# Per-slot column skews for the `ha` and `wa` SBUF arenas that back the activation pool and the weight pool

A Trainium2 kernel in Tile, reviewed for correctness before it was run.

## The reference

~~~python
import math
import jax, jax.numpy as jnp
from jax import lax
import numpy as np
D_MODEL = 1024
BATCH = 1
SEQ = 512
DEPTH = 1
DEC_BATCH = 1
DEC_SEQ = 1024
PAST_LEN = 128
GDN_HEADS = 4
GDN_DK = 128
GDN_DV = 128
GDN_CONV = 5
GDN_CHUNK = 64
GDN_Q_W = GDN_HEADS * GDN_DK
GDN_V_W = GDN_HEADS * GDN_DV
GDN_QKV_W = 2 * GDN_Q_W + GDN_V_W
HG_HEADS = 4
HG_DK = 128
HG_DV = 128
HG_CHUNK = 16
HG_K_W = HG_HEADS * HG_DK
HG_V_W = HG_HEADS * HG_DV
D_FF = -(-8 * D_MODEL // (3 * 256)) * 256
NORM_EPS = 1e-6
IN_SIZES = (GDN_QKV_W, GDN_V_W, 2 * GDN_HEADS, 2 * GDN_HEADS, HG_K_W, 2 * HG_K_W, HG_V_W, HG_V_W, 2 * D_MODEL)
IN_WIDTH = sum(IN_SIZES)
IN_SPLITS = [sum(IN_SIZES[:i + 1]) for i in range(len(IN_SIZES) - 1)]
kernel_name = 'hybrid_gdn_hgrn2_bidir_encoder'
def rms_norm(x, w):
    xf = x.astype(jnp.float32)
    y = xf * lax.rsqrt(jnp.mean(xf * xf, axis=-1, keepdims=True) + NORM_EPS)
    return (y * w.astype(jnp.float32)).astype(x.dtype)
def l2norm(x):
    return x * lax.rsqrt(jnp.sum(x * x, axis=-1, keepdims=True) + NORM_EPS)
def centred_dwconv(x, w):
    k = w.shape[0]
    return lax.conv_general_dilated(x, w[:, None, :].astype(x.dtype), window_strides=(1,),
                                    padding=[(k // 2, k // 2)],
                                    dimension_numbers=('NWC', 'WIO', 'NWC'),
                                    feature_group_count=x.shape[-1])
def to_heads(t, n_heads):
    b, l, _ = t.shape
    return t.reshape(b, l, n_heads, -1).transpose(0, 2, 1, 3)
def flip_seq(t):
    return jnp.flip(t, axis=2)
def gated_delta_chunked(q, k, v, g, beta):
    b_, h_, l_, dk = q.shape
    dv = v.shape[-1]
    c = GDN_CHUNK
    n = l_ // c
    q = q.reshape(b_, h_, n, c, dk)
    k = k.reshape(b_, h_, n, c, dk)
    v = v.reshape(b_, h_, n, c, dv)
    g = g.reshape(b_, h_, n, c)
    beta = beta.reshape(b_, h_, n, c)
    cum = jnp.cumsum(g, axis=-1)
    causal = jnp.tril(jnp.ones((c, c), bool))
    strict = jnp.tril(jnp.ones((c, c), bool), -1)
    decay = jnp.exp(jnp.where(causal, cum[..., :, None] - cum[..., None, :], -jnp.inf))
    kb = k * beta[..., None]
    a_mat = jnp.where(strict, jnp.einsum('bhncd,bhnsd->bhncs', kb, k) * decay, 0.0)
    rhs = jnp.concatenate([v * beta[..., None], kb * jnp.exp(cum)[..., None]], axis=-1)
    sol = lax.linalg.triangular_solve(a_mat, rhs, left_side=True, lower=True, unit_diagonal=True)
    u, w = sol[..., :dv], sol[..., dv:]
    qk = jnp.einsum('bhncd,bhnsd->bhncs', q, k) * decay
    q_dec = q * jnp.exp(cum)[..., None]
    k_dec = k * jnp.exp(cum[..., -1:] - cum)[..., None]
    last = jnp.exp(cum[..., -1])
    def step(s, inp):
        qk_n, qd_n, kd_n, u_n, w_n, last_n = inp
        v_new = u_n - jnp.einsum('bhcd,bhde->bhce', w_n, s)
        o = jnp.einsum('bhcd,bhde->bhce', qd_n, s) + jnp.einsum('bhcs,bhse->bhce', qk_n, v_new)
        s = s * last_n[..., None, None] + jnp.einsum('bhcd,bhce->bhde', kd_n, v_new)
        return s, o
    xs = (jnp.moveaxis(qk, 2, 0), jnp.moveaxis(q_dec, 2, 0), jnp.moveaxis(k_dec, 2, 0),
          jnp.moveaxis(u, 2, 0), jnp.moveaxis(w, 2, 0), jnp.moveaxis(last, 2, 0))
    s0 = jnp.zeros((b_, h_, dk, dv), q.dtype)
    _, o = lax.scan(step, s0, xs)
    return jnp.moveaxis(o, 0, 2).reshape(b_, h_, l_, dv)
def gla_chunked(q, k, v, logf):
    b_, h_, l_, dk = q.shape
    dv = v.shape[-1]
    c = HG_CHUNK
    n = l_ // c
    q = q.reshape(b_, h_, n, c, dk)
    k = k.reshape(b_, h_, n, c, dk)
    logf = logf.reshape(b_, h_, n, c, dk)
    v = v.reshape(b_, h_, n, c, dv)
    cum = jnp.cumsum(logf, axis=3)
    q_dec = q * jnp.exp(cum)
    k_inv = k * jnp.exp(-cum)
    k_dec = k * jnp.exp(cum[..., -1:, :] - cum)
    last = jnp.exp(cum[..., -1, :])
    causal = jnp.tril(jnp.ones((c, c), bool))
    attn = jnp.where(causal, jnp.einsum('bhncd,bhnsd->bhncs', q_dec, k_inv), 0.0)
    o_intra = jnp.einsum('bhncs,bhnse->bhnce', attn, v)
    def step(s, inp):
        qd_n, kd_n, v_n, last_n = inp
        o = jnp.einsum('bhcd,bhde->bhce', qd_n, s)
        s = s * last_n[..., None] + jnp.einsum('bhcd,bhce->bhde', kd_n, v_n)
        return s, o
    xs = (jnp.moveaxis(q_dec, 2, 0), jnp.moveaxis(k_dec, 2, 0), jnp.moveaxis(v, 2, 0), jnp.moveaxis(last, 2, 0))
    s0 = jnp.zeros((b_, h_, dk, dv), q.dtype)
    _, o_inter = lax.scan(step, s0, xs)
    return (o_intra + jnp.moveaxis(o_inter, 0, 2)).reshape(b_, h_, l_, dv)
def hybrid_layer(x, w_in, conv_w, a_log, dt_bias, gdn_norm_w, lb, hg_norm_w, w_br_gdn, w_br_hg, w_out,
                 n_pre_mix, n_post_mix, n_pre_ffn, n_post_ffn, w_gate, w_up, w_down):
    bsz, seqlen, _ = x.shape
    f32 = jnp.float32
    h = rms_norm(x, n_pre_mix)
    proj = h @ w_in
    qkv_g, z_g, a_g, b_g, q_h, f_h, i_h, g_h, gate_raw = jnp.split(proj, IN_SPLITS, axis=-1)
    qkv = jax.nn.silu(centred_dwconv(qkv_g, conv_w).astype(f32))
    q, k, v = jnp.split(qkv, [GDN_Q_W, 2 * GDN_Q_W], axis=-1)
    q = l2norm(to_heads(q, GDN_HEADS)) * (GDN_DK ** -0.5)
    k = l2norm(to_heads(k, GDN_HEADS))
    v = to_heads(v, GDN_HEADS)
    a = a_g.astype(f32).reshape(bsz, seqlen, 2, GDN_HEADS)
    g = -jnp.exp(a_log.astype(f32)) * jax.nn.softplus(a + dt_bias.astype(f32))
    g = jnp.transpose(g, (2, 0, 3, 1))
    beta = jnp.transpose(jax.nn.sigmoid(b_g.astype(f32).reshape(bsz, seqlen, 2, GDN_HEADS)), (2, 0, 3, 1))
    o_a = gated_delta_chunked(q, k, v, g[0], beta[0]) + flip_seq(
        gated_delta_chunked(flip_seq(q), flip_seq(k), flip_seq(v), flip_seq(g[1]), flip_seq(beta[1])))
    o_a = o_a.transpose(0, 2, 1, 3)
    o_a = rms_norm(o_a, gdn_norm_w) * jax.nn.silu(z_g.astype(f32).reshape(bsz, seqlen, GDN_HEADS, GDN_DV))
    y_a = o_a.reshape(bsz, seqlen, GDN_V_W).astype(x.dtype) @ w_br_gdn
    qh = to_heads(jax.nn.silu(q_h.astype(f32)), HG_HEADS) * (HG_DK ** -0.5)
    lbf = lb.astype(f32)
    f = lbf + (1.0 - lbf) * jax.nn.sigmoid(f_h.astype(f32).reshape(bsz, seqlen, 2, HG_K_W))
    logf = jnp.transpose(jnp.log(f).reshape(bsz, seqlen, 2, HG_HEADS, HG_DK), (2, 0, 3, 1, 4))
    kh = jnp.transpose((1.0 - f).reshape(bsz, seqlen, 2, HG_HEADS, HG_DK), (2, 0, 3, 1, 4))
    ih = to_heads(i_h.astype(f32), HG_HEADS)
    o_b = gla_chunked(qh, kh[0], ih, logf[0]) + flip_seq(
        gla_chunked(flip_seq(qh), flip_seq(kh[1]), flip_seq(ih), flip_seq(logf[1])))
    o_b = o_b.transpose(0, 2, 1, 3)
    o_b = rms_norm(o_b, hg_norm_w) * jax.nn.silu(g_h.astype(f32).reshape(bsz, seqlen, HG_HEADS, HG_DV))
    y_b = o_b.reshape(bsz, seqlen, HG_V_W).astype(x.dtype) @ w_br_hg
    gates = jax.nn.sigmoid(gate_raw.astype(f32)).reshape(bsz, seqlen, 2, D_MODEL)
    merged = (gates[:, :, 0] * y_a.astype(f32) + gates[:, :, 1] * y_b.astype(f32)).astype(x.dtype)
    x = x + rms_norm(merged @ w_out, n_post_mix)
    h2 = rms_norm(x, n_pre_ffn)
    ff = (jax.nn.silu(h2 @ w_gate) * (h2 @ w_up)) @ w_down
    return x + rms_norm(ff, n_post_ffn)
def setup_inputs(seed: int = 0) -> dict:
    key = jax.random.key(seed)
    ks = jax.random.split(key, 24)
    f32 = jnp.float32
    def nrm(k, shape, fan_in):
        return jax.random.normal(k, shape, f32) * (fan_in ** -0.5)
    def gain(k, shape):
        return 1.0 + 0.05 * jax.random.normal(k, shape, f32)
    dt = jnp.exp(jax.random.uniform(ks[5], (DEPTH, 2, GDN_HEADS), f32, math.log(1e-3), math.log(1e-1)))
    return {
        'x_prompt': jax.random.normal(ks[0], (BATCH, SEQ, D_MODEL), f32),
        'x_sample': jax.random.normal(ks[1], (DEC_BATCH, DEC_SEQ, D_MODEL), f32),
        'w_in': nrm(ks[2], (DEPTH, D_MODEL, IN_WIDTH), D_MODEL),
        'conv_w': nrm(ks[3], (DEPTH, GDN_CONV, GDN_QKV_W), GDN_CONV),
        'gdn_a_log': jnp.log(jax.random.uniform(ks[4], (DEPTH, 2, GDN_HEADS), f32, 1.0, 16.0)),
        'gdn_dt_bias': dt + jnp.log(-jnp.expm1(-dt)),
        'gdn_norm_w': gain(ks[6], (DEPTH, GDN_DV)),
        'hgrn_lb_logits': 0.5 * jax.random.normal(ks[7], (DEPTH, 2, HG_K_W), f32),
        'hgrn_norm_w': gain(ks[8], (DEPTH, HG_DV)),
        'w_branch_gdn': nrm(ks[9], (DEPTH, GDN_V_W, D_MODEL), GDN_V_W),
        'w_branch_hgrn': nrm(ks[10], (DEPTH, HG_V_W, D_MODEL), HG_V_W),
        'w_out': nrm(ks[11], (DEPTH, D_MODEL, D_MODEL), D_MODEL),
        'norm_pre_mix': gain(ks[12], (DEPTH, D_MODEL)),
        'norm_post_mix': gain(ks[13], (DEPTH, D_MODEL)),
        'norm_pre_ffn': gain(ks[14], (DEPTH, D_MODEL)),
        'norm_post_ffn': gain(ks[15], (DEPTH, D_MODEL)),
        'w_ffn_gate': nrm(ks[16], (DEPTH, D_MODEL, D_FF), D_MODEL),
        'w_ffn_up': nrm(ks[17], (DEPTH, D_MODEL, D_FF), D_MODEL),
        'w_ffn_down': nrm(ks[18], (DEPTH, D_FF, D_MODEL), D_FF),
    }
def reference(x_prompt, x_sample, w_in, conv_w, gdn_a_log, gdn_dt_bias, gdn_norm_w, hgrn_lb_logits,
              hgrn_norm_w, w_branch_gdn, w_branch_hgrn, w_out, norm_pre_mix, norm_post_mix,
              norm_pre_ffn, norm_post_ffn, w_ffn_gate, w_ffn_up, w_ffn_down):
    lb_sm = jax.nn.softmax(hgrn_lb_logits.astype(jnp.float32), axis=0)
    lb_all = jnp.cumsum(lb_sm, axis=0) - lb_sm[0:1]
    y_prompt = x_prompt
    y_sample = x_sample
    for l in range(DEPTH):
        layer_params = (w_in[l], conv_w[l], gdn_a_log[l], gdn_dt_bias[l], gdn_norm_w[l], lb_all[l],
                        hgrn_norm_w[l], w_branch_gdn[l], w_branch_hgrn[l], w_out[l], norm_pre_mix[l],
                        norm_post_mix[l], norm_pre_ffn[l], norm_post_ffn[l], w_ffn_gate[l], w_ffn_up[l],
                        w_ffn_down[l])
        y_prompt = hybrid_layer(y_prompt, *layer_params)
        y_sample = hybrid_layer(y_sample, *layer_params)
    return (y_prompt, y_sample)
_drawn_inputs = setup_inputs
def setup_inputs(seed=0):
    import zlib
    import numpy as np
    out = dict(_drawn_inputs(seed))
    spreads = {}
    factors = {}
    for name, (base, spread) in spreads.items():
        noise = np.random.default_rng([zlib.crc32(name.encode()), seed]).standard_normal(out[name].shape)
        drawn = base * np.exp(spread * noise) if base else spread * noise
        out[name] = __import__('jax').numpy.asarray(drawn.astype(out[name].dtype))
    for name, factor in factors.items():
        out[name] = (out[name] * factor).astype(out[name].dtype)
    return out
~~~

## The kernel before

This version passed the check below.

Parts that the change does not touch are left out, as marked.

~~~python
import heapq
from contextlib import ExitStack, contextmanager
import numpy as np
import concourse.bacc as bacc
import concourse.bass as bass
import concourse.tile as tile
from concourse import mybir
from concourse._compat import with_exitstack
from concourse.bass_utils import run_bass_kernel_spmd
F32 = mybir.dt.float32
F32R = mybir.dt.float32r
I32 = mybir.dt.int32
AF = mybir.ActivationFunctionType
ALU = mybir.AluOpType
PSUM = bass.MemoryType.PSUM
DRAM = bass.MemoryType.DRAM
P = 128
D = 1024
KD = D // P
HEADS = 4
DFF = 2816
NFF = DFF // P
EPS = 1e-6
NEG = -1e30
TB = 512
SEQS = ((0, 1), (1, 2))
NBLK = 3
NTOK = NBLK * TB
C_Z, C_A, C_QH, C_FH, C_IH, C_GH, C_GATE, C_AB = 1536, 2048, 2064, 2576, 3600, 4112, 4624, 6672
QSCALE = 128.0 ** -0.5
TBUFS = 8
NW = 6
NH = NFF // 2
MIXER = ("ones", "offd", "m_all", "m_b", "mbd")
RBUFS = 1
WBUFS = (2, 2, 2)
HOLD = ((3, 2, 1, 2), (2, 2, 2, 2))
MSTEP = (24, 28)
PAIR = False
SKEW = 48
URGENT = 100
PO = False
NVEC = 88
AHEAD = {0: 6672, 1: 1536, 3: 2064, 7: 4112 - 512}
TOKENS, NORMED = 14.0, 30.0
QSQ = P * EPS ** 0.5
EPSQ = P * EPS * EPS
class Op:
    __slots__ = ("idx", "eng", "meth", "args", "kw", "occ", "dur", "tiles", "need", "succ", "rel", "prio", "form", "unit",
                 "asked", "port", "part")
class VT:
    __slots__ = ("name", "pool", "cols", "dtype", "log", "ops", "left", "at", "fin", "use", "shape", "units")
class Seg:
    def __init__(self, name, count, opens=None, closes=None, waits=(), under=()):
        self.name, self.count, self.opens, self.closes = name, count, opens, closes
        self.waits, self.under = waits, under
class Pool:
    def __init__(self, name, count, width, kind="SB", segs=None, pairs=0):
        self.segs = segs or [Seg(name, count)]
        self.name, self.width, self.kind, self.pairs = name, width, kind, pairs
        self.count = sum(s.count for s in self.segs)
        self.tiles = []
        self.queue = []
    def begin(self, nops, cuts):
        self.who = [None] * self.count
        self.fin = [{} for _ in range(self.count)]
        self.when = [0.0] * self.count
        self.load = np.zeros(nops + 1, dtype=np.int64)
        self.live = {k: sum(v.ops[-1].idx < c for v in self.tiles) for k, c in cuts.items()}
        self.cuts = cuts
        cap = np.zeros(nops + 1, dtype=np.int64)
        low = 0
        for s in self.segs:
            s.low = low
            low += s.count
            s.a = cuts.get(s.opens, 0)
            s.b = cuts.get(s.closes, nops + 1)
            cap[s.a:s.b] += s.count
        for v in self.tiles:
            self.load[v.ops[0].idx:v.ops[-1].idx + 1] += v.units
        assert int((self.load - cap).max()) <= 0, (self.name, (self.load - cap).max(), (self.load - cap).argmax())
        self.load -= cap
        past = [v.ops[0].idx for v in self.tiles if v.ops[-1].idx >= min(s.b for s in self.segs)]
        self.mixed = min(past) if past else nops + 1
    def take(self, v, front):
        a, z = v.ops[0].idx, v.ops[-1].idx
        n = v.units
        if a > front and int(self.load[front:a].max()) + n > 0:
            return None
        segs = []
        for s in self.segs:
            if a >= s.a and z < s.b and not any(p.live[c] for p, c in s.waits):
                segs.append(s)
        short = [s for s in segs if s.closes]
        if short and z >= self.mixed:
            segs = short + [s for s in segs if not s.closes and s.opens is None and a >= s.a and short[0].opens]
        best = None
        whole = 0
        for s in segs:
            for i in range(s.low, s.low + s.count - n + 1, n):
                if all(w is None for w in self.who[i:i + n]):
                    t = max(self.when[i:i + n])
                    if n == 1 and self.pairs:
                        split = i ^ 1 >= self.count or self.who[i ^ 1] is None
                        whole += split
                        t = (split, t)
                    else:
                        t = (0, t)
                    if z >= self.mixed:
                        t = (segs.index(s),) + t
                    if best is None or t < best[0]:
                        best = (t, i, s)
        if best is None:
            return None
        if n == 1 and self.pairs and best[0][-2] and whole < 2 * self.pairs and a > front:
            return None
        i, s = best[1:]
        self.load[front:max(a, front)] += n
        for k in range(i, i + n):
            self.who[k] = v
        v.at = i
        fins = [self.fin[k] for k in range(i, i + n)]
        for p, b, e in s.under:
            fins += p.fin[b:e]
        return fins
    def give(self, v):
        for k in range(v.at, v.at + v.units):
            self.who[k] = None
            self.fin[k] = v.fin
            self.when[k] = max(v.fin.values())
        for k, c in self.cuts.items():
            if v.ops[-1].idx < c:
                self.live[k] -= 1
        self.load[:v.ops[-1].idx + 1] -= v.units
class Tape:
    LAT = {("ACT", "PE"): 54, ("DVE", "PE"): 55, ("PE", "POOL"): 61, ("DVE", "POOL"): 86, ("ACT", "POOL"): 77,
           ("POOL", "POOL"): 78}
    TAIL = {"ACT": 95, "DVE": 75, "POOL": 40}
    LANES = 8
    SWITCH = 110
    FULL = (P, P)
    ENTER = 55
    NEAR = 300
    GROUP = 4
    AHEAD = 500
    RATE = 260.0
    SLACK = {"sync": 600, "vector": 100, "scalar": 100, "gpsimd": 100, "tensor": 100}
    class Eng:
        def __init__(self, tape, name):
            self.tape, self.name = tape, name
        def __getattr__(self, meth):
            def call(*args, **kw):
                return self.tape.add(self.name, meth, args, kw)
            return call
    ENGS = {"tensor": "PE", "vector": "DVE", "scalar": "ACT", "gpsimd": "POOL", "sync": "SP"}
    def __init__(self, nc):
        self.nc = nc
        self.fake = bacc.Bacc("TRN2", target_bir_lowering=False, num_devices=1)
        for n in self.ENGS:
            setattr(self, n, Tape.Eng(self, n))
        self.ops = []
        self.vts = {}
        self.pools = {}
        self.masks = {}
        self.cuts = {}
        self.count = 0
        self.part = (0, False)
        self.shift = 0
    def apart(self, pairs=False):
        self.part = (self.part[0] + 1, pairs)
    @contextmanager
    def sooner(self, n):
        self.shift += n
        yield
        self.shift -= n
    def cut(self, name):
        self.cuts[name] = len(self.ops)
    def tile(self, pool, shape, dtype, name):
        self.count += 1
        v = VT()
        v.name = "v%d_%s" % (self.count, name)
        cols = 1
        for n in shape[1:]:
            cols *= n
        v.pool, v.cols, v.dtype, v.shape = pool, cols, dtype, shape
        v.units = 1 if pool.kind != "SB" else -(-cols // pool.width)
        v.log, v.ops, v.at = [], [], None
        self.vts[v.name] = v
        return self.fake.dram_tensor(v.name, shape, dtype, kind="Internal").ap()
    def foot(self, ap, v):
        if v.pool.kind == bass.MemoryType.DRAM:
            lo = hi = ap.offset
            for s, n in ap.ap:
                hi += s * (n - 1)
            return lo, hi + 1, 1
        dims = [tuple(x) for x in ap.ap]
        (s0, n0), rest = dims[0], dims[1:]
        p0, off = divmod(ap.offset, v.cols)
        assert n0 == 1 or s0 == v.cols, (v.name, dims)
        key = (tuple(rest), off)
        m = self.masks.get(key)
        if m is None:
            m = 1 << off
            for s, n in rest:
                if s == 0 or n == 1:
                    continue
                done = 1
                base = m
                while done < n:
                    k = min(done, n - done)
                    m |= m << (s * k) if k == done else 0
                    if k != done:
                        part = base
                        for i in range(done, n):
                            m |= part << (s * i)
                        done = n
                    else:
                        done *= 2
            self.masks[key] = m
        return p0, p0 + n0, m
    @staticmethod
    def free_size(ap):
        n = 1
        for s in ap.shape[1:]:
            n *= s
        return n
    @staticmethod
    def row(a, b):
        r = 1 << 30
        for x in (a, b):
            k = 1
            for s, n in reversed([tuple(d) for d in x.ap]):
                if n > 1 and s != k:
                    break
                k *= n
            r = min(r, k)
        return max(1, r)
    def cost(self, o, out, ins, scal):
        e, m = o.eng, o.meth
        n = self.free_size(out)
        def psum(a):
            v = self.vts.get(a.tensor.name)
            return v is not None and v.pool.kind == bass.MemoryType.PSUM
        if m == "dma_start":
            vo = self.vts.get(out.tensor.name)
# ... lines 246 to 570 left out
class Plan:
    FIXED = {"PE": 0.0, "DVE": 0.06, "ACT": 0.19, "POOL": 0.12}
    RATE = {"DVE": 1.05e-3, "ACT": 0.68e-3, "POOL": 2.2e-3}
# ... lines 574 to 620 left out
    def tile(self, pool, shape, dtype, name, tag, bufs):
        t = pool.tile(shape, dtype, name=name, tag=tag, bufs=bufs)
# ... lines 623 to 670 left out
def layer(ctx, tc, x_p, x_s, w_out, n_post_mix, n_post_ffn, w_down, vec, xt_p, xt_s, w_in, w_br, w_gate, w_up,
# ... lines 672 to 725 left out
    def split(hi, lo, raw, eng=None):
        act(hi, raw, AF.Copy)
        tt(lo, raw, hi.bitcast(F32), ALU.subtract, eng)
    hpool, wpool = Pool("h", 4, KD * TB), Pool("w", NW, 1024)
    big = Pool("big", 0, TB + 4, segs=[
        Seg("la", 36, closes="ops"), Seg("ba", 16),
        Seg("xa", 10, "ring", "down", [(wpool, "ring")], [(wpool, 0, NW)]),
        Seg("da", 42, "down", None, [(hpool, "down")], [(hpool, 0, 4)])], pairs=3)
    big.segs[3].waits.append((big, "down"))
    big.segs[3].under.append((big, 52, 62))
# ... lines 736 to 740 left out
    class Space:
        def __init__(self, name, pool=None, kind="SB"):
            self.name, self.pool, self.kind = name, pool, kind
        def tile(self, shape, dtype, name=None, tag=None, bufs=1):
# ... lines 745 to 750 left out
            elif p is None:
# ... lines 752 to 757 left out
                p = small[key]
                assert p.kind != "SB" or n <= p.width
            return nc.tile(p, shape, dtype, name or tag)
    const, dram = Space("const"), Space("dram", None, bass.MemoryType.DRAM)
    psm = psx = Space("ps", bank)
    hp, wraw, wsp, xp = Space("hp", hpool), Space("wraw"), Space("wsp", wpool), Space("xp", xpool)
    gp, op, q2, sp2 = [Space(n) for n in ("gp", "op", "q2", "sp2")]
    fp, q3, s3 = [Space(n) for n in ("fp", "q3", "s3")]
    rp, tp, sp, hgp = [Space(n) for n in ("rp", "tp", "sp", "hgp")]
    h3, fr, xpp = [Space(n) for n in ("h3", "fr", "xpp")]
    def ctile(shape, name, dtype=F32):
        return const.tile(shape, dtype, name=name, tag=name)
# ... lines 770 to 774 left out
    ones_r = nc.tile(rpool, [P, P], F32R, "ones_r")
# ... lines 776 to 798 left out
    o_sc = dram.tile([8, NBLK, P, TB], F32, name="o_sc")
    g_sc = dram.tile([16, NBLK, P, TB], F32, name="g_sc")
    x2_sc = dram.tile([NTOK, D], F32, name="x2_sc")
# ... lines 802 to 812 left out
    def h_tiles():
        return [pl.tile(hp, [P, KD, TB], F32R, n, n, 2) for n in ("h_hi", "h_lo")]
    def px():
        return pl.tile(psx, [P, TB], F32, "px", "px", 5)
    def pm():
        return pl.tile(psm, [P, TB], F32, "pm", "pm", 3)
    def t4(ap):
        return ap.rearrange("p (t c) -> p t c", c=P)
    def rstd_of(pool, ss, scale, tag):
        v = pool.tile([P, 1], F32, name=tag + "v", tag="rs_v", bufs=4)
        y = pool.tile([P, 1], F32, name=tag + "y", tag="rs_y", bufs=4)
        u = pool.tile([P, 1], F32, name=tag + "u", tag="rs_u", bufs=4)
# ... lines 825 to 831 left out
    def raw_w():
        return pl.tile(wraw, [P, 1024], F32, "raw", "raw", WBUFS[0])
    def whl():
        return [pl.tile(wsp, [P, 1024], F32R, n, n, WBUFS[i]) for i, n in enumerate(("whi", "wlo"), 1)]
# ... lines 836 to 848 left out
    def col_sums(ps, v):
        hl = pl.tile(wsp, [P, 1024], F32R, "whl", "whl", 6)
# ... lines 851 to 854 left out
    def gt_(tag, bufs):
        return pl.tile(gp, [P, TB], F32, tag, tag, bufs)
    def ht_(tag, bufs):
        return pl.tile(hgp, [P, TB], F32, tag, tag, bufs)
    def pad_():
        return pl.tile(gp, [P, TB + 4], F32, "pad", "pad", 4)
    def wf_(name):
        return pl.tile(gp, [P, 1032], F32, name, "wf", 2)
    def blk(name):
        return pl.tile(tp, [P, TB + 4], F32, name, "t", TBUFS)[:, 0:TB]
    def sblk(name):
        return pl.tile(tp, [P, P], F32, name, "ts", 6)
# ... lines 867 to 941 left out
    def rstd_row(blk_):
        ss, v, y, u = [sp.tile([P, 4], F32, name=n, tag=n, bufs=2) for n in ("ss4", "v4", "y4", "u4")]
        for t in range(4):
            xs = pl.tile(gp, [P, D], F32, "xw", "xw", 4)
# ... lines 946 to 1061 left out
    def ab_part(q):
# ... lines 1063 to 1087 left out
        cr_sc = dram.tile([8, 1024], F32, name="cr_sc", tag="cr_sc", bufs=2)
# ... lines 1089 to 1091 left out
        cols = rp.tile([P, 8, 4, 4], F32, name="cols", tag="cols")
# ... lines 1093 to 1098 left out
        nbc = rp.tile([P, 8, 2, 4], F32, name="nbc", tag="nbc")
        nec = rp.tile([P, 8, 2, 4], F32, name="nec", tag="nec")
# ... lines 1101 to 1132 left out
    def inverse(n_i, u_sc, w_sc, inv_end, mkey):
        R = P // n_i
        nr = 32 // R
        iu = wf_("iu")[:, 0:1024].rearrange("p (a b) -> p a b", b=32)
        iw = gp.tile([P, 512], F32, name="iw", tag="iw")[:, 0:nr * 32].rearrange("p (a b) -> p a b", b=32)
        itmp = gp.tile([P, 136], F32, name="itmp", tag="itmp")
# ... lines 1139 to 1158 left out
    def gdn_in(q, h, out):
# ... lines 1160 to 1163 left out
        for b in range(nb):
            for d in range(2):
# ... lines 1166 to 1173 left out
                vc = sp.tile([P, 4], F32, name="vc", tag="vc", bufs=8)
# ... lines 1175 to 1242 left out
    def gdn_mix(q, h, gi):
        nb, nt, ni, n_i = q.nb, q.nt, q.ni, q.n_i
        kT, ktok, vtok, Dm, vcs = gi[1], gi["ktok"], gi["vtok"], gi["D"], gi["vc"]
        u_sc = dram.tile([64, 1024], F32, name="u_sc", tag="u_sc", bufs=4)
        w_sc = dram.tile([64, 1024], F32, name="w_sc", tag="w_sc", bufs=4)
        U = [pl.tile(gp, [P, 1024], F32, "us", "us", 2)[:, 0:nb * TB] for _ in range(2)]
# ... lines 1249 to 1267 left out
        U = [t4(u) for u in U]
# ... lines 1269 to 1277 left out
        for b in range(nb):
# ... lines 1279 to 1282 left out
            for d in range(2):
# ... lines 1284 to 1286 left out
                el = sp.tile([P, 4], F32, name="el", tag="el", bufs=8)
# ... lines 1288 to 1302 left out
        def merges():
# ... lines 1304 to 1317 left out
            if nb == 1:
                wf = wf_("wfb")
                W = [t4(wf[:, d * TB:(d + 1) * TB]) for d in range(2)]
            else:
                W = [t4(wf_("wfb")[:, 0:nb * TB]) for d in range(2)]
            V = pl.tile(tp, [P, TB], F32, "vf", "vf", 1)[:, 0:n8 * 64].rearrange("p (t c) -> p t c", c=64)
# ... lines 1324 to 1363 left out
        for step in range(nt):
# ... lines 1365 to 1396 left out
            for d, tg, b, t, tsl in pos:
                if step < nt - 1:
                    pu = px()
                    mm(pu[:, 0:P], ktok[b][:, tsl], vks[d])
                    sn = pl.tile(tp, [P, P], F32, "sn", "sn%d" % d, 2)
# ... lines 1402 to 1564 left out
    def hg_pre(h, out, b, d, part):
# ... lines 1566 to 1572 left out
        cx = pl.tile(tp, [P, TB + 4], F32, "cx", "t", TBUFS).rearrange("p (t c) -> p t c", c=129)
# ... lines 1574 to 1615 left out
        et = sp.tile([P, 4], F32, name="et", tag="et", bufs=8)
# ... lines 1617 to 1676 left out
    def open_p2():
        npm = op.tile([P, D], F32, name="npm")
        dma(npm, n_post_mix.to_broadcast([P, D]))
        P2["npm"] = npm
    def p2_load(b):
        q2 = P2["q"]
        o_hi, o_lo = P2["o", b] = h_tiles()
        for k in range(8):
            orw = q2.tile([P, TB], F32, name="orw", tag="orw", bufs=3)
            dma(orw, o_sc[k, b])
            split(o_hi[:, k, :], o_lo[:, k, :], orw)
    def p2_branch(*bs):
# ... lines 1689 to 1691 left out
        else:
            for b in bs:
                P2["m", b] = [q2.tile([P, 2, TB], F32, name="mt", tag="mt", bufs=8) for _ in range(4)]
# ... lines 1695 to 1704 left out
        for c, z, b in todo:
# ... lines 1706 to 1710 left out
            gt = q2.tile([P, TB], F32, name="gt", tag="gt", bufs=3)
# ... lines 1712 to 1728 left out
    wo_sc = [dram.tile([4, P, D], F32, name="wo_sc%d" % i) for i in range(2)]
    def out_right(j):
        b1, b2 = [gp.tile([P, D], F32, name="wo", tag="wo", bufs=2) for _ in range(2)]
# ... lines 1732 to 1740 left out
    def p2_both():
        q2 = P2["q"]
        ys = [q2.tile([P, D], F32, name="ym", tag="ym", bufs=5) for _ in range(8)]
# ... lines 1744 to 1747 left out
        sums = [q2.tile([P, 2, TB], F32, name="s1m", tag="s1m", bufs=2) for _ in range(2)]
        L = {}
        def left(p, i, v):
            if p not in L:
                L[p] = pl.tile(hp, [P, KD * TB], F32R, "lm", "lm", 2).rearrange("p (s i k m) -> p s i k m", s=2, i=2, k=2)
# ... lines 1753 to 1825 left out
    def p2_out(b, side):
        q2 = P2["q"]
        m_hi, m_lo = P2["m"]
        ys = [q2.tile([P, D], F32, name="ym", tag="ym", bufs=5) for _ in range(4)]
# ... lines 1830 to 1853 left out
    def p2_norm(b):
# ... lines 1855 to 1857 left out
        def first(t):
# ... lines 1859 to 1862 left out
            else:
                xts[t] = q2.tile([P, D], F32, name="xt2_", tag="xt2_", bufs=2)
                dma(xts[t], x_rows(tg))
            junk = q2.tile([P, D], F32, name="junk2", tag="junk2", bufs=1)
            ss = sq.tile([P, 1], F32, name="ss2", tag="ss2", bufs=4)
# ... lines 1868 to 1870 left out
        def second(t):
# ... lines 1872 to 1875 left out
            junk = q2.tile([P, D], F32, name="junk2", tag="junk2", bufs=1)
            ss = sq.tile([P, 1], F32, name="ss2", tag="ss2", bufs=4)
# ... lines 1878 to 1889 left out
    def x2_norm(tg, i):
        xt = h3.tile([P, TB], F32, name="xt3", tag="xt3", bufs=4)
# ... lines 1892 to 1897 left out
    def x2_cols(xt, i):
# ... lines 1899 to 1901 left out
        hg = h3.tile([P, TB], F32, name="hgn", tag="hgn", bufs=2)
# ... lines 1903 to 1932 left out
    def hops():
        for p in range(7):
            hop[p] = pl.tile(hp if p in (2, 3) else xp, [P, 2, 4, TB], F32R, "hop", "hop", 7)
# ... lines 1936 to 1989 left out
    for t in range(4):
        xt = xpp.tile([P, D], F32, name="xp2", tag="xp2", bufs=4)
# ... lines 1992 to 1996 left out
    a_sc = [[dram.tile([NH, P, n * 2 * P], F32, name="a%d_sc%d" % (n, p)) for p in range(7)] for n in (2, 1)]
    t_sc = [dram.tile([NH, P, D], F32, name="t_sc%d" % p) for p in range(2)]
# ... lines 1999 to 2002 left out
    def spill(j, z, fs):
        s1 = fr.tile([P, TB // (z + 1)], F32, name="s1", tag="s1", bufs=2)
        quarters(s1, *fs, lambda p, v: dma(a_sc[z][p][j], v), nc.gpsimd)
    def alone(j):
        h_hi, h_lo = h2[0]
        fs = []
        for f in (j, j + NH):
            pss = []
            for w in (w_gate, w_up):
                wh, wl = get_w(w[f], KD, P)
                pz = px()
                for k in range(KD):
                    mm3(pz, wh[:, k, :], wl[:, k, :], h_hi[:, k, :], h_lo[:, k, :], k == 0, k == KD - 1)
                pss.append(pz)
                step()
            s = fr.tile([P, TB], F32, name="s3", tag="s3", bufs=2)
            swish(s, pss[0])
            tt(s, pss[0], s, ALU.mult)
            tt(s, pss[1], s, ALU.mult)
            fs.append(s)
        half = [slice(z * 2 * P, (z + 1) * 2 * P) for z in range(2)]
        spill(j, 1, [fs[0][:, half[0]], fs[1][:, half[0]], fs[0][:, half[1]], fs[1][:, half[1]]])
    ring = []
    def seven(w, j):
        a = []
        for f in (j, j + NH):
            raw = raw_w()
            dma(raw, w[f])
            a += [raw[:, 0:TB], raw[:, TB:2 * TB]]
        c11, c12, c21, c22 = [fr.tile([P, TB], F32, name="c_", tag="c_", bufs=8) for _ in range(4)]
        def use(p, v):
            if ring:
                t = ring.pop(0)
                ring.append(t)
            else:
                t = pl.tile(wsp, [P, 1024], F32R, "whl", "whl", 6)
            hl = [t[:, z * TB:(z + 1) * TB] for z in range(2)]
            split(*hl, v)
            wh, wl = [x.rearrange("p (k m) -> p k m", m=P) for x in hl]
            x = hop[p]
            ps = px()
            for k in range(4):
                mm3(ps, wh[:, k, :], wl[:, k, :], x[:, 0, k, :], x[:, 1, k, :], k == 0, k == 3)
            if p == 0:
                copy(c11, ps)
            elif p == 5:
                tt(c12, c11, ps, ALU.add)
            elif p == 6:
                tt(c21, c12, ps, ALU.add)
            elif p == 4:
                tt(c22, c21, ps, ALU.add)
                tt(c12, c12, ps, ALU.add)
            else:
                c = {1: c11, 3: c21, 2: c12}[p]
                tt(c, c, ps, ALU.add)
        quarters(fr.tile([P, TB], F32, name="s1w", tag="s1w", bufs=1), *a, use, nc.gpsimd)
        return c11, c12, c21, c22
    def right(j):
        b1, b2 = [fr.tile([P, D], F32, name="wd", tag="wd", bufs=2) for _ in range(2)]
        dma(b1, w_down[j * P:(j + 1) * P, :])
        dma(b2, w_down[(j + NH) * P:(j + NH + 1) * P, :])
        (b11, b12), (b21, b22) = [(b[:, 0:TB], b[:, TB:D]) for b in (b1, b2)]
        tt(b11, b12, b11, ALU.subtract, nc.gpsimd)
        tt(b12, b22, b12, ALU.subtract, nc.gpsimd)
        tt(b22, b22, b11, ALU.subtract, nc.gpsimd)
        tt(b21, b21, b22, ALU.subtract, nc.gpsimd)
        dma(t_sc[0][j], b1)
        dma(t_sc[1][j], b2)
    def both(j):
        fs = seven(w_gate, j)
        for c in fs:
            t = fr.tile([P, TB], F32, name="s3", tag="s3", bufs=2)
            swish(t, c)
            tt(c, c, t, ALU.mult)
        for c, u in zip(fs, seven(w_up, j)):
            tt(c, c, u, ALU.mult)
        f11, f12, f21, f22 = fs
        spill(j, 0, [f11, f21, f12, f22])
    def x2_tile(tg):
        xt = q3.tile([P, D], F32, name="xt4", tag="xt4", bufs=5)
        dma(xt, x2_sc[tg * P:(tg + 1) * P, :])
        return xt
    def finish(tg, ac, s2):
        xt = x2_tile(tg)
        v, y, u = [s3.tile([P, 1], F32, name=n, tag=n, bufs=4) for n in ("v3", "y3", "u3")]
        act(y, s2[:, 0:1], AF.Ln, bias=s2[:, 1:2], scale=1.0 / D)
        act(y, y, AF.Exp, scale=-0.5)
        with nc.sooner(60):
            ts(v, s2[:, 0:1], 1.0 / D, ALU.mult, s2[:, 1:2], ALU.add)
            stt(u, y, v, y, ALU.mult, ALU.mult)
            ts(u, u, -0.5, ALU.mult, 1.5, ALU.add)
            tt(y, y, u, ALU.mult)
        for z in range(2):
            zs = slice(z * TB, (z + 1) * TB)
            stt(xt[:, zs], ac[:, zs], y, xt[:, zs], ALU.mult, ALU.add)
            dma(y_rows(tg)[:, zs], xt[:, zs])
    def down():
        tgs = [[4, 5, 6, 7, 0, 1], [8, 9, 10, 11, 2, 3]]
        acc = [[None] * 6 for _ in range(2)]
        s2 = [[s3.tile([P, 2], F32, name="s2y", tag="s2y", bufs=12) for _ in range(6)] for _ in range(2)]
        lo, hi = slice(0, TB), slice(TB, D)
        src = {0: (0, lo), 1: (NH, lo), 2: (NH, hi), 3: (t_sc[1], lo), 4: (t_sc[0], lo), 5: (t_sc[1], hi),
               6: (t_sc[0], hi)}
        def square(h, i, z):
            junk = fp.tile([P, TB], F32, name="junk3", tag="junk3", bufs=1)
            a = acc[h][i][:, z]
            act(junk, a, AF.Square, accum_out=s2[h][i][:, int(z is hi):int(z is hi) + 1])
            if z is hi:
                s = s2[h][i][:, 1:2]
                ts(s, s, 1.0 / D, ALU.mult, EPS, ALU.add)
            tt(a, a, npf[:, z], ALU.mult, None if z is lo and h and i > 1 else nc.gpsimd)
        def evict(p, i, ps):
            if p == 0:
                for h in range(2):
                    acc[h][i] = fp.tile([P, D], F32, name="acc", tag="acc", bufs=12)
                copy(acc[0][i][:, lo], ps)
                return
            a0, a1 = acc[0][i], acc[1][i]
            if p == 5:
                tt(a0[:, hi], a0[:, lo], ps, ALU.add)
            elif p == 6:
                tt(a1[:, lo], a0[:, hi], ps, ALU.add)
            elif p == 4:
                tt(a1[:, hi], a1[:, lo], ps, ALU.add)
                tt(a0[:, hi], a0[:, hi], ps, ALU.add)
                square(1, i, hi)
            elif p == 2:
                tt(a0[:, hi], a0[:, hi], ps, ALU.add)
                square(0, i, hi)
            else:
                h = int(p == 3)
                tt(acc[h][i][:, lo], acc[h][i][:, lo], ps, ALU.add)
                square(h, i, lo)
                finish(tgs[h][i], acc[h][i], s2[h][i])
        def left(p, g, k, lefts):
            n = min(4, NH - k)
            raw = wraw.tile([P, 4, 2 * P], F32, name="ra", tag="ra", bufs=1)[:, 0:n]
            dma(raw, a_sc[g // 2][p][k:k + n, :, g % 2 * 2 * P:(g % 2 + 1) * 2 * P].rearrange("j p m -> p j m"))
            t = pl.tile(xp, [P, 2, n, 2 * P], F32R, "lt", "lt", 3)
            split(t[:, 0], t[:, 1], raw)
            for j in range(n):
                lefts[k + j] = (t[:, 0, j, :], t[:, 1, j, :])
        def rights_of(p, k, rights):
            base, cs = src[p]
            n = min(2, NH - k)
            raw = wraw.tile([P, 2, TB], F32, name="rb", tag="rb", bufs=1)[:, 0:n]
            if isinstance(base, int):
                dma(raw, w_down[(base + k) * P:(base + k + n) * P, cs].rearrange("(j p) m -> p j m", p=P))
            else:
                dma(raw, base[k:k + n, :, cs].rearrange("j p m -> p j m"))
            t = pl.tile(xp, [P, 2, n, TB], F32R, "rt", "rt", 6)
            split(t[:, 0], t[:, 1], raw)
            for j in range(n):
                rights[k + j] = (t[:, 0, j, :], t[:, 1, j, :])
        npf = None
        for p in (0, 5, 6, 4, 2, 1, 3):
            if p == 4:
                npf = fp.tile([P, D], F32, name="npf", tag="npf", bufs=1)
                dma(npf, n_post_ffn.to_broadcast([P, D]))
            rights = {}
            for g in (2, 0, 1):
                lefts = {}
                for k in range(0, NH, 2):
                    if k % 4 == 0:
                        left(p, g, k, lefts)
                    if g == 2:
                        rights_of(p, k, rights)
                ps = [px(), px()]
                todo = [(k, z) for k in range(NH) for z in range(2)]
                if p == 3 and g == 1:
                    todo.sort(key=lambda x: x[1])
                for k, z in todo:
                    (ah, al), (bh, bl) = lefts[k], rights[k]
                    zs = slice(z * P, (z + 1) * P)
                    mm(ps[z], ah[:, zs], bh, k == 0, False)
                    mm(ps[z], ah[:, zs], bl, False, False)
                    mm(ps[z], al[:, zs], bh, False, k == NH - 1)
                for z in range(2):
                    evict(p, 2 * g + z, ps[z])
    for j in range(NH):
        if j == 3:
            nc.cut("ops")
            back.append(hops())
        alone(j)
    step(1000)
    both(0)
    for _ in range(2):
        t = pl.tile(hp, [P, KD * TB], F32R, "ring", "ring", 2)
        ring.extend(t[:, 1024 * z:1024 * z + 1024] for z in range(4))
    nc.cut("ring")
    for j in range(1, NH):
        both(j)
        if 1 < j < NH - 1:
            for i in range(NH * (j - 2) // (NH - 3), NH * (j - 1) // (NH - 3)):
                right(i)
    nc.cut("down")
    down()
    order = nc.schedule()
    def arena(stack, name, cols, dtype, **kw):
        return stack.enter_context(tc.tile_pool(name=name, bufs=1, **kw)).tile([P, cols], dtype, name=name + "_a")
    col = {}
    ends = [0, 0]
    for p in small.values():
        if p.kind == "SB":
            b = p in brief
            col[p] = ends[b]
            ends[b] += p.count * p.width
    sa = arena(ctx, "sa", ends[0], F32)
    ba = arena(ctx, "ba", 16 * big.width, F32)
    hs, rs = ExitStack(), ExitStack()
    ra = arena(ctx, "ra", P, F32R)
    ha = arena(hs, "ha", 4 * hpool.width, F32R)
    w1 = ExitStack()
    wa = arena(w1, "wa", NW * 1024, F32R)
    sm = arena(rs, "sm", ends[1], F32, side="right")
    la = arena(rs, "la", 36 * big.width, F32, side="right")
    opened = {"la": la, "ba": ba}
    real = {}
    for p in [bank] + [p for p in small.values() if p.kind == bass.MemoryType.DRAM]:
        pool = ctx.enter_context(tc.tile_pool(name=p.name, bufs=1, space=DRAM if p.kind == bass.MemoryType.DRAM else PSUM))
        for k in range(p.count):
            real[p, k] = pool.tile(p.tiles[0].shape, F32, name="%s%d" % (p.name, k))
    def home(v):
        p = v.pool
        if p.kind != "SB":
            return real[p, v.at], 0
        if p is big or p is xpool:
            s = [s for s in p.segs if s.low <= v.at][-1]
            if s.name not in opened:
                if s.name == "xr":
                    rs.close()
                else:
                    w1.close()
                    if s.name == "da":
                        hs.close()
                opened[s.name] = arena(w1 if s.name == "xa" else ctx, s.name, s.count * p.width + (SKEW if p is xpool else 0),
                                       F32R if p is xpool else F32, side="right" if p is xpool else "left")
            return opened[s.name], (v.at - s.low) * p.width
        if p is hpool or p is wpool:
            return (ha if p is hpool else wa), v.at * p.width
        if p is rpool:
            return ra, 0
        if p in brief:
            return sm, col[p] + v.at * p.width
        return sa, col[p] + v.at * p.width
    nc.home = home
    with tc.manual_schedule():
        nc.emit(order)
_INS = ('x_prompt', 'x_sample', 'w_out', 'norm_post_mix', 'norm_post_ffn', 'w_ffn_down')
def _tiles(w):
    k, m = w.shape
    return np.ascontiguousarray(w.reshape(k // P, P, m // P, P).transpose(2, 1, 0, 3).reshape(m // P, P, k))
def _layouts(a):
    w = np.asarray(a['w_in'])[0]
    ab = np.zeros((D, P), w.dtype)
    for g in range(4):
        ab[:, 32 * g:32 * g + 4] = w[:, C_A + 4 * g:C_A + 4 * g + 4]
    vec = np.zeros((P, NVEC), w.dtype)
    def put(c, v):
        v = np.asarray(v).reshape(-1, P)
        vec[:, c:c + len(v)] = v.T
    put(0, a['norm_pre_mix'])
    put(8, a['norm_pre_ffn'])
    put(16, a['gdn_norm_w'])
    put(17, a['hgrn_norm_w'])
    put(18, np.asarray(a['hgrn_lb_logits'])[0])
    put(26, np.asarray(a['conv_w'])[0])
    for d in range(2):
        vec[32 * d:32 * d + 4, 86] = np.asarray(a['gdn_dt_bias'])[0, d]
        vec[32 * d:32 * d + 4, 87] = np.asarray(a['gdn_a_log'])[0, d]
    br = [_tiles(np.asarray(a[n])[0]) for n in ('w_branch_gdn', 'w_branch_hgrn')]
    return {'vec': vec,
            'xt_prompt': np.ascontiguousarray(np.asarray(a['x_prompt'])[0].T),
            'xt_sample': np.ascontiguousarray(np.asarray(a['x_sample'])[0].T),
            'w_in': _tiles(np.concatenate([w[:, :C_A], w[:, C_QH:], ab], axis=1)),
            'w_branch': np.ascontiguousarray(np.concatenate(br, axis=2)),
            'w_gate': _tiles(np.asarray(a['w_ffn_gate'])[0]),
            'w_up': _tiles(np.asarray(a['w_ffn_up'])[0])}
_LAY = ('vec', 'xt_prompt', 'xt_sample', 'w_in', 'w_branch', 'w_gate', 'w_up')
def kernel(**inputs):
    arrays = {n: np.asarray(inputs[n]) for n in _INS}
    arrays.update(('lay_' + n, v) for n, v in _layouts(inputs).items())
    nc = bacc.Bacc("TRN2", target_bir_lowering=False, num_devices=1)
    aps = {n: nc.dram_tensor(n, a.shape, mybir.dt.from_np(a.dtype), kind="ExternalInput").ap()
           for n, a in arrays.items()}
    outs = [nc.dram_tensor(n, arrays[s].shape, F32, kind="ExternalOutput").ap()
            for n, s in (('y_prompt', 'x_prompt'), ('y_sample', 'x_sample'))]
    with tile.TileContext(nc) as tc:
        layer(tc, *[aps[n] for n in _INS], *[aps['lay_' + n] for n in _LAY], *outs)
    res = run_bass_kernel_spmd(nc, [arrays], core_ids=[0])
    r = res.results[0]
    return r['y_prompt'], r['y_sample']
~~~

## The change

The change staggers the start columns of the slots in the two matmul operand arenas, so that slots no longer begin at exact multiples of the pool width. Two tables, `HSKEW` and `WSKEW`, give each slot of `hpool` and `wpool` a small extra offset. Both arenas grow by 64 columns to hold the offsets. Scheduling, slot assignment and arithmetic stay as they were.

~~~diff
--- before.py
+++ after.py
@@ -37,8 +37,9 @@
 HOLD = ((3, 2, 1, 2), (2, 2, 2, 2))
 MSTEP = (24, 28)
 PAIR = False
 SKEW = 48
+HSKEW, WSKEW = (0, 24, 48, 2), (0, 4, 8, 12, 16, 20)
 URGENT = 100
 PO = False
 NVEC = 88
 AHEAD = {0: 6672, 1: 1536, 3: 2064, 7: 4112 - 512}
@@ -2210,11 +2211,11 @@
     sa = arena(ctx, "sa", ends[0], F32)
     ba = arena(ctx, "ba", 16 * big.width, F32)
     hs, rs = ExitStack(), ExitStack()
     ra = arena(ctx, "ra", P, F32R)
-    ha = arena(hs, "ha", 4 * hpool.width, F32R)
+    ha = arena(hs, "ha", 4 * hpool.width + 64, F32R)
     w1 = ExitStack()
-    wa = arena(w1, "wa", NW * 1024, F32R)
+    wa = arena(w1, "wa", NW * 1024 + 64, F32R)
     sm = arena(rs, "sm", ends[1], F32, side="right")
     la = arena(rs, "la", 36 * big.width, F32, side="right")
     opened = {"la": la, "ba": ba}
     real = {}
@@ -2238,9 +2239,9 @@
                 opened[s.name] = arena(w1 if s.name == "xa" else ctx, s.name, s.count * p.width + (SKEW if p is xpool else 0),
                                        F32R if p is xpool else F32, side="right" if p is xpool else "left")
             return opened[s.name], (v.at - s.low) * p.width
         if p is hpool or p is wpool:
-            return (ha if p is hpool else wa), v.at * p.width
+            return (ha if p is hpool else wa), v.at * p.width + (HSKEW if p is hpool else WSKEW)[v.at]
         if p is rpool:
             return ra, 0
         if p in brief:
             return sm, col[p] + v.at * p.width
~~~

## The check

The check is the build for the chip, then a run in the instruction-level simulator with its race detector on. The run must end, and the outputs must be finite and agree with the reference within bounds. The ways it can end:

A. it passes
B. a data race: two accesses to the same memory (SBUF, PSUM or DRAM) that nothing orders, a PSUM bank conflict among them
C. a semaphore race: a wait that different increments can meet, or an increment or clear that is not ordered with a wait and can change what the wait sees
D. deadlock or hang: instructions wait on each other for ever, whether the build finds the cycle, the simulator stops, or the run times out
E. NaN or inf turns up in an output or on the way
F. wrong values: finite, but they differ from the reference by more than the check allows
G. a read of memory that was never written or still holds another tile's data, or an access out of bounds
H. the build refuses the kernel: no space, an operand or instruction that the hardware rules do not allow, or a check of the builder such as low-precision accumulation
I. the chip stops the program with an error

## The review, before the run

**Slot intervals of `ha`, the main risk.** `hpool = Pool("h", 4, KD * TB)`, so the width is 8 × 512 = 4096 columns. With `v.at * p.width + HSKEW[v.at]` the slots become:
- slot 0: [0, 4096)
- slot 1: [4120, 8216)
- slot 2: 8192 + 48, so [8240, 12336)
- slot 3: 12288 + 2, so [12290, 16386)

Slots 0, 1 and 2 are disjoint because their skews rise. The skew then falls from 48 to 2, so slot 3 begins 46 columns before slot 2 ends. Columns 12290..12335 belong to both slots.

**Is the shared strip used?** Every visible `hpool` tile fills the full width:
- `h_tiles` is `[P, KD, TB]`.
- `hop` is `[P, 2, 4, TB]`.
- `lm` and `ring` are `[P, KD * TB]`.

No tile leaves its last 46 columns idle. In an `h_*` tile, the end of slot 2 is k = 7, tokens 466..511. The start of slot 3 is k = 0, tokens 0..45.

**Are slots 2 and 3 live together?** `take` picks the free slot with the smallest `when`, and the lowest index on a tie. The first hi/lo pair therefore tends to land in slots 0 and 1, and the next pair in slots 2 and 3. The pool has four slots and `h_tiles` asks for pairs with 2 buffers each. The FFN phase also holds `h2[0]` (two tiles) next to two `hop` tiles, which fills all four slots.

**What is corrupted.** `p2_load` shows the write pattern: for each k, `split(o_hi[:, k, :], o_lo[:, k, :], orw)`. With hi in slot 2 and lo in slot 3, lo k = 0 is written early. Writing hi k = 7 later replaces lo[k = 0, tokens 0..45] with full-size activations. A residual meant to be a small rounding remainder becomes an order-one value in 128 of 1024 contraction rows. That is an error of roughly sqrt(1/8), about a third, of the product for those tokens. With the opposite slot order or write order, the hi tile's tail is damaged instead. Every later weight tile that multiplies this block sees the damage.

**Does any guard stop it earlier?** `Pool.take` and `foot` work on virtual tiles and slot numbers, so the planner still believes the slots are disjoint. Both slots are slices of one arena tile `ha`, so the check on bytes belonging to an earlier tile has nothing to refuse.

**Ordering.** No explicit semaphore appears in the visible code. Tile follows accesses to the real arena, so overlapping accesses should get waits in emission order. The wrong overwrite would then be ordered and not reported as a race. The body of `emit` is not shown, so a race keeps a small chance. Dependencies point back along the emission order, so they form no cycle.

**`wa`.** The width is 1024 and the skews 0, 4, …, 20 rise, so slot i covers [1028i, 1028i + 1024). The last slot ends at 6164, within 6144 + 64 = 6208. Safe.

**Bounds of `ha`.** Slot 3 ends at 16386, within 16384 + 64 = 16448. No access leaves the arena. The gaps between slots are never read.

**Alignment and dtype.** Skews are whole fp32 columns, so every start is a multiple of 4 bytes, as the Trainium skill's "SBUF — State Buffer" page requires. Both arenas remain `F32R`. Safe.

**Space.** The growth is 2 × 64 × 4 = 512 bytes per partition. In the first phase the visible `ba`, `ra`, `ha`, `wa` and `la` total 198464 bytes of roughly 212992 usable. `sa` and `sm` share the rest. `da` needs 21672 columns against 22656 freed by `ha` and `wa`. The sizes of `sa`, `sm` and the `xpool` arena are not fully visible, so a small risk of refusal remains.

**NaN.** The overlapping bytes hold finite split values. The gates are sigmoids and the GDN keys are normalised, so wrong inputs should stay finite.

**PSUM.** Banks, accumulation flags and `px`/`pm` tiles are untouched. Safe.

The place that deserves the least trust is the last entry of `HSKEW = (0, 24, 48, 2)`.

A 1%, B 6%, C 1%, D 1%, E 2%, F 83%, G 2%, H 3%, I 1%.

Forecast: F

## The result

The version gave wrong values.

~~~text
output 0 (1, 512, 1024): relative error 1.448e-01 (under 2e-2 is asked for); farthest at (0, 41, 68): -0.9799619913101196 for 2.3205816745758057
output 1 (1, 1024, 1024): relative error 2.248e-01 (under 2e-2 is asked for); farthest at (0, 535, 685): -3.5699517726898193 for 0.5186007618904114
~~~

## Why

The fault is the last entry of `HSKEW, WSKEW = (0, 24, 48, 2), (0, 4, 8, 12, 16, 20)`, used by `return (ha if p is hpool else wa), v.at * p.width + (HSKEW if p is hpool else WSKEW)[v.at]`.

`hpool` is built as `Pool("h", 4, KD * TB)`, so a slot is 4096 columns wide. Slot 2 starts at 8192 + 48 and covers [8240, 12336). Slot 3 starts at 12288 + 2 and covers [12290, 16386). Columns 12290 to 12335, 46 in all, belong to both. Before the change the slots met at 12288 and shared nothing.

The visible tiles of this pool fill their slots, so the strip carries data in each of them. The planner does not see the overlap. `take` reasons about slot numbers, and `foot` about columns of a virtual tile. Slots 2 and 3 both come into use: `take` prefers the smallest `when`, and an untouched slot keeps 0.0.

Take one case, with `o_hi` in slot 2 and `o_lo` in slot 3. The trip k = 0 of `split(o_hi[:, k, :], o_lo[:, k, :], orw)` writes the remainder for tokens 0..45 at the head of slot 3. If the trips run in code order, k = 7 later writes `o_hi` tokens 466..511 over that strip. A small remainder is replaced by full-size activations, and the product that uses `o_lo` is wrong for tokens 0..45.

The tool's worst points fit damage at the head of slot 3. In output 0 the farthest point is token 41 of block 0. In output 1 it is token 535, which is token 23 of its second 512-token block. Both lie among the first 46 tokens of a block. Two points are a sign, not a proof, because the recurrences also carry errors along the sequence.

No bounds or stale-tile check is offended: both slots are slices of the one arena `ha`, and slot 3 ends at 16386 of 16448 columns. The run reported no race. That fits accesses to the real arena being ordered as emitted, though `emit` is not printed.

No repair is shown. The smallest one is to raise the last entry to at least 48, for example `HSKEW = (0, 24, 48, 48)`, not run. Slot 3 would then cover [12336, 16432), clear of slot 2 and inside the arena. Any value from 48 to 64 satisfies both limits. Continuing the step of 24 to 72 would end at 16456, 8 columns past the arena, unless the `+ 64` also grew. By that arithmetic such a repair separates the storage, so it would remove the overlap itself and not merely quiet the comparison.

`WSKEW` has nothing to do with it: slot i of `wa` covers [1028i, 1028i + 1024) and the last ends at 6164 of 6208. The two `+ 64` enlargements are harmless, and the skews need both: without them slot 3 of `ha` would end at 16386 of 16384 and the last slot of `wa` at 6164 of 6144.

The evidence does not settle which tiles sat in slots 2 and 3 at each moment, which of them were damaged, or how much each damaged tile adds to 1.448e-01 and 2.248e-01.

## On a chip

It would do harm there too: two live tiles are given the same SBUF columns, so the later write replaces the earlier data whatever runs the program. This rests on the address arithmetic in the code; no chip run is shown.

## The review in hindsight

The review was right. What decided it was listing the four slot intervals and noticing that "The skew then falls from 48 to 2, so slot 3 begins 46 columns before slot 2 ends." It then checked that the tiles fill their width, that both slots can be live, and that the planner cannot see the overlap.

Its main case, `lo` k = 0 damaged for tokens 0..45, agrees with the reported worst tokens 41 and 23 of their blocks.

One sentence is half wrong: "With the opposite slot order or write order, the hi tile's tail is damaged instead." The write order half holds: with hi in slot 2, writing lo k = 0 after hi k = 7 damages the hi tail. The slot order half does not: with hi in slot 3 and lo in slot 2, writing in ascending k puts lo k = 7 over the head of hi, k = 0, tokens 0..45. The tail of slot 2 is damaged only if the head of slot 3 is written later. The slip does not touch the forecast.

## What to carry to other kernels

When a per-slot offset is added to packed storage, write out the start and end of every slot: each offset must be at least as large as the one before it, and the last end must lie inside the arena. Enlarging the arena covers only the second condition. Where a planner tracks virtual tiles and places them in one large real tile, an overlap between slots can pass the build and the race detector and show up only as wrong numbers, as it did here.
